# A change to a kernel

A Trainium2 kernel in raw Bass. Each change is traced through the code before it is run; then its result is given, and at the end why.

## The inputs

From the reference program:

~~~python
D_MODEL = 1024
BATCH = 1
SEQ = 256
DEPTH = 2
N_EVEN = (DEPTH + 1) // 2
N_ODD = DEPTH // 2
D_A = D_MODEL // 2
A_CONV = 3
D_B = D_MODEL // 2
POOL_WINDOWS = (2, 4, 8, 16)
POOL_GROUPS = len(POOL_WINDOWS)
POOL_GC = D_B // POOL_GROUPS
EV_IN = 3 * D_A + D_B
EV_MIX = D_A + D_B
D_C = D_MODEL // 2
HEAD_DIM = 64
H_C = D_C // HEAD_DIM
Q_BLOCK = 128
D_D = D_MODEL // 2
D_CONV = 31
OD_IN = 3 * D_C + H_C + 2 * D_D
OD_MIX = D_C + D_D
D_FF = int(math.ceil((8 * D_MODEL / 3) / 256) * 256)
ALPHA = (2.0 * DEPTH) ** 0.25
BETA = (8.0 * DEPTH) ** -0.25
LN_EPS = 1e-5
ATTN_HEADS = 8
ATTN_WIDTH = ATTN_HEADS * HEAD_DIM
GLA_HEADS = 4
GLA_DK = 64
GLA_DV = 128
GLA_K_WIDTH = GLA_HEADS * GLA_DK
GLA_V_WIDTH = GLA_HEADS * GLA_DV
GLA_GATE_RANK = 16
GLA_TAU = 16.0
GLA_CHUNK = 64
MIX_WIDTH = ATTN_WIDTH + GLA_V_WIDTH
IN_WIDTH = 3 * ATTN_WIDTH + 2 * GLA_K_WIDTH + 2 * GLA_V_WIDTH + GLA_GATE_RANK
D_FF_2 = -(-8 * D_MODEL // (3 * 256)) * 256
ROPE_THETA = 500000.0
def setup_inputs(seed=0):
    out = dict(first_inputs(seed))
    for name, value in second_inputs(seed + 1).items():
        if name != "x":
            out[name + "_2"] = value
    return out
def setup_inputs(seed=0):
    import zlib
    import numpy as np
    out = dict(_drawn_inputs(seed))
    spreads = {}
    factors = {'od_cn_b': 3.993}
    for name, (base, spread) in spreads.items():
        noise = np.random.default_rng([zlib.crc32(name.encode()), seed]).standard_normal(out[name].shape)
        drawn = base * np.exp(spread * noise) if base else spread * noise
        out[name] = __import__('jax').numpy.asarray(drawn.astype(out[name].dtype))
    for name, factor in factors.items():
        out[name] = (out[name] * factor).astype(out[name].dtype)
    return out
~~~

## The kernel

This version passes the check below. Parts that the changes do not touch are left out, as marked.

~~~python
from contextlib import ExitStack
import concourse.bass as bass
from concourse import mybir
ALU = mybir.AluOpType
ACT = mybir.ActivationFunctionType
AX_X = mybir.AxisListType.X
F32 = mybir.dt.float32
F32R = mybir.dt.float32r
I32 = mybir.dt.int32
P = 128
D = 1024
SEQ = 256
NT = SEQ // P
KD = D // P
CH = 512
# ... lines 16 to 18 left out
KF = D_FF // P
HALF = D // 2
DEPTH = 2
ALPHA = (2.0 * DEPTH) ** 0.25
LN_EPS = 1e-5
RMS_EPS = 1e-6
HEADS = 8
HD = 64
# ... lines 27 to 32 stand in the diff
GLA_H = 4
GLA_DK = 64
GLA_DV = 128
GLA_SCALE = GLA_DK ** -0.5
GLA_TAU = 16.0
DILATED = ((128, 1), (512, 4), (2048, 16))
WINDOWS = (2, 4, 8, 16)
PAD = 16
LAYERS = ("even", "odd", "hyb", "hyb")
# ... lines 42 to 47 left out
GATES = 8
TINY = {1: (0, GATES), 2: (GATES, RANK), 3: (GATES + RANK, RANK)}
TINY_W = GATES + 2 * RANK
LEVELS = (128, 64, 32, 16, 8, 4, 2, 1)
C_IDENT = 0
C_ONE = C_IDENT + P
C_CAUSAL = C_ONE + 1
C_DIL = C_CAUSAL + P
C_COS = C_DIL + 3 * P
# ... lines 57 to 63 stand in the diff
PARAMS = 16 * 7
N_RAW = 4
N_W = 12
LOOP = 3
def shape_constants():
    import numpy as np
# ... lines 70 to 83 left out
    for t in range(NT):
        c[:, C_COS + ROPE_HALF * t:C_COS + ROPE_HALF * (t + 1)] = np.cos(ang[P * t:P * (t + 1)])
        c[:, C_SIN + ROPE_HALF * t:C_SIN + ROPE_HALF * (t + 1)] = np.sin(ang[P * t:P * (t + 1)])
    for n, m in enumerate(LEVELS[1:]):
        blk = i // (2 * m)
        right = i // m % 2
        c[:, C_LEVEL + P * n:C_LEVEL + P * (n + 1)] = (
# ... lines 91 to 97 stand in the diff
    def at(self, layer, i):
        return self.layers.index(layer) * self.per + i + 1
class Chain:
    def __init__(self, eng, sem):
        self.eng, self.sem, self.n = eng, sem, 0
    def step(self, ins):
        self.n += 1
        ins.then_inc(self.sem, 1)
        return self.n
# ... lines 107 to 116 left out
def blocks_kernel(nc, a, out):
    ctx = ExitStack()
    with ctx:
        top = [1280]
        def place(name, shape, dt, at=None):
            size = 4
            for n in shape[1:]:
                size *= n
            if at is None:
                at = top[0]
                top[0] += (size + 31) // 32 * 32
            return nc.alloc_sbuf_tensor_at(name, list(shape), dt, offset=at), at
        raw, _ = place("raw", [P, N_RAW, 2 * CH], F32)
        w_hi, _ = place("w_hi", [P, N_W, 2 * CH], F32R)
        w_lo, _ = place("w_lo", [P, N_W, 2 * CH], F32R)
        x, _ = place("x", [P, NT, D], F32)
        a_hi, at_a = place("a_hi", [P, KD, SEQ], F32R)
        a_lo, _ = place("a_lo", [P, KD, SEQ], F32R)
        h_hi, at_h = place("h_hi", [P, KF, SEQ], F32R)
        h_lo, at_hl = place("h_lo", [P, KF, SEQ], F32R)
        rows, at_rows = place("rows", [P, 3, D], F32)
        nbuf, _ = place("nbuf", [P, D], F32)
        const, _ = place("const", [P, N_CONST], F32)
        pcol, _ = place("pcol", [P, 4, N_ROWS], F32)
        w_up, _ = place("w_up", [2 * RANK, 2, SEQ], F32)
        tiny_hi, _ = place("tiny_hi", [P, KD, GATES], F32R)
# ... lines 143 to 148 stand in the diff
        assert top[0] <= nc.SBUF_PARTITION_SIZE_BYTES, top[0]
        tiny_raw, _ = place("tiny_raw", [P, KD, TINY_W], F32, at_s)
        prow, _ = place("prow", [N_ROWS, HALF], F32, at_s + 4096)
        squares, _ = place("squares", [P, D], F32, at_s)
        Y_LO = KF - KD
        at_m = at_h + KD * SEQ * 4
        def scratch(name, shape, slot):
            return place(name, shape, F32, int(at_m + 4096 * slot))[0]
# ... lines 157 to 159 left out
        qT, _ = place("qT", [P, 4, SEQ], F32, at_hl + Y_LO * SEQ * 4)
        kT, _ = place("kT", [P, 4, SEQ], F32, at_h)
        p_v = scratch("p_v", [P, NT, CH], 2)
        y_tok = scratch("y_tok", [P, NT, CH], 6)
        N_PROBS = 4
        probs = late("probs", [P, N_PROBS, 3 * P], 0)
        probsT = late("probsT", [P, 2, 3 * P], 6144)
        o_bias, _ = place("o_bias", [P, HEADS, 3 * P], F32, at_rows + 4 * D)
# ... lines 168 to 176 left out
        e_pool = scratch("e_pool", [P, 4, SEQ], 5.75)
        e_y = scratch("e_y", [P, 4, SEQ], 0)
        e_u, _ = place("e_u", [P, 4, PAD + SEQ], F32, at_h)
        e_sA, _ = place("e_sA", [P, 4, PAD + SEQ], F32, at_hl + Y_LO * SEQ * 4)
        e_edge, _ = place("e_edge", [P, 4, PAD], F32, at_hl + (Y_LO + 5) * SEQ * 4)
# ... lines 182 to 194 stand in the diff
        g_qkT = scratch("g_qkT", [P, 4, SEQ], 3)
        g_v = scratch("g_v", [P, NT, CH], 4)
        g_r = scratch("g_r", [P, NT, CH], 5)
        g_o = scratch("g_o", [P, NT, CH], 0)
        g_z, _ = place("g_z", [P, 2, SEQ], F32, at_s)
        g_e, _ = place("g_e", [P, 2, SEQ], F32, at_s + 2048)
        g_b, _ = place("g_b", [P, 2, SEQ], F32, at_s + 4096)
        g_lowT, _ = place("g_lowT", [2 * RANK, SEQ], F32, at_s + 6400)
        g_x = scratch("g_x", [P, 2, 2, SEQ], 6)
        g_att, _ = place("g_att", [P, 2 * GLA_H, P], F32, at_h + 4 * SEQ * 4)
        g_far, _ = place("g_far", [P, GLA_H, P], F32, at_hl + (Y_LO + 4) * SEQ * 4)
        ident = const[:, C_IDENT:C_IDENT + P]
# ... lines 207 to 223 left out
        ps = ctx.enter_context(nc.psum_tensor("ps", [P, 8, CH], F32))
        acc, tb = ps[:, 0:4, :], ps[:, 4:8, :]
        IN_BANK = ((0, 2), (1, 3))
# ... lines 227 to 249 left out
        def sem(name):
            return ctx.enter_context(nc.semaphore(name))
# ... lines 252 to 254 left out
        def stage(name, per, layers=None):
            return Stage(sem(name), per, every if layers is None else layers)
        raw_in = [sem(f"raw_in{i}") for i in range(N_RAW)]
        x_in = [[sem(f"x_in{t}_{h}") for h in range(2)] for t in range(NT)]
        const_in, prow_in, params_in, rows_in, out_done = sem("const_in"), sem("prow_in"), sem("params_in"), sem("rows_in"), sem("out_done")
# ... lines 260 to 272 left out
        scaled2 = stage("scaled2", NT, [k for k in bounds if pre[k]])
        x_sum = stage("x_sum", NT, [k for k in bounds if pre[k]])
        x_ready = stage("x_ready", NT, bounds)
        act_step, dve_step, pool_step = sem("act_step"), sem("dve_step"), sem("pool_step")
        set_up, tiny_high, params_turned, params_out = sem("set_up"), sem("tiny_high"), sem("params_turned"), sem("params_out")
# ... lines 278 to 289 stand in the diff
        qk_turned, q_out, k_out = stage("qk_turned", 4, attn), stage("q_out", 2, attn), stage("k_out", 2, attn)
        logits, lows, weighed = stage("logits", HEADS, attn), stage("lows", HEADS, attn), stage("weighed", HEADS, attn)
        p_turned, attended = stage("p_turned", HEADS, attn), stage("attended", HEADS, attn)
        p_even, p_odd_a, p_odd_v = stage("p_even", HEADS // 2, attn), stage("p_odd_a", HEADS // 2, [1]), stage("p_odd_v", HEADS // 2, hyb)
        shared = stage("shared", NT, attn)
# ... lines 295 to 336 left out
        def tile_done(eng, t, l, phase, c=0):
            if t == 0:
                eng.wait_ge(acc_done, acc_at(l, phase, c))
            else:
                last = {"A": U_A[l] + 3, "B": U_B[l] + KD - 1, "C": U_C[l] + 3, "D": U_D[l] + KF - 1}[phase]
                eng.wait_ge(w_used, c * 4 + (last + 1) if phase in "AC" else last + 1)
# ... lines 343 to 410 left out
        def _(pe):
# ... lines 412 to 489 left out
            def turn_x(kk, t):
# ... lines 491 to 495 left out
                for h in range(2):
# ... lines 497 to 501 left out
                    tr.then_inc(x_turned.sem, 1)
            def turn_blocks(bank, src, col, st):
                for b in range(2):
                    for t in range(NT):
                        tr = nc.tensor.transpose(tb[:, bank, SEQ * b + P * t:SEQ * b + P * (t + 1)],
                                                 src[:, t, col + P * b:col + P * (b + 1)], ident)
                tr.then_inc(st.sem, 1)
            def turn_tile(bank, src, st):
                for b in range(4):
                    tr = nc.tensor.transpose(ps[:, bank, P * b:P * (b + 1)], src[:, P * b:P * (b + 1)], ident)
                tr.then_inc(st.sem, 1)
            def tiny(l, bank, st):
# ... lines 514 to 521 left out
                mm.then_inc(st.sem, 1)
            def low_rank(l, bank, st):
# ... lines 524 to 529 left out
                mm.then_inc(st.sem, 1)
            def even_hook(c, q):
                if (c, q) == (1, 3):
# ... lines 533 to 536 left out
                    tr.then_inc(params_turned, 1)
# ... lines 538 to 549 left out
            def even_rest():
# ... lines 551 to 553 left out
                for i in range(2):
                    for g in range(2 * i, 2 * i + 2):
                        mm = nc.tensor.matmul(tb[:, i, SEQ * (g % 2):SEQ * (g % 2 + 1)], w_grp[:, g, :], e_pool[:, g, :],
                                              start=True, stop=True)
                    mm.then_inc(e_turned.sem, 1)
# ... lines 559 to 569 left out
                out_units(0, range(1, KD), 1)
            def odd_hook(c, q):
                if (c, q) == (0, 2):
# ... lines 573 to 580 stand in the diff
                    turn_qk(1, 0)
                if (c, q) == (4, 1):
                    pe.wait_ge(a_out, out_at(1, 3, 1))
# ... lines 584 to 600 stand in the diff
                pe.wait_ge(shared.sem, shared.at(1, 1))
                out_units(1, range(3), 1)
                for t in range(NT):
# ... lines 604 to 610 left out
            def hyb_hook(l):
                def hook(c, q):
                    if (c, q) == (0, 2):
                        low_rank(l, 0, l_sum)
                    if (c, q) == (1, 1):
                        pe.wait_ge(l_out.sem, l_out.at(l, 0))
                        for b in range(2):
                            mm = nc.tensor.matmul(tb[:, 2, SEQ * b:SEQ * (b + 1)], w_up[:, l - 2, P * b:P * (b + 1)], g_lowT[:, :],
                                                  start=True, stop=True)
                        mm.then_inc(z_done.sem, 1)
# ... lines 621 to 634 left out
            def level(l, n):
# ... lines 636 to 652 left out
                mm.then_inc(g_pair.sem, 1)
# ... lines 654 to 667 left out
            def linear_values(l):
                pe.wait_ge(g_kept.sem, g_kept.at(l, NL))
                pe.wait_ge(a_out, out_at(l, NA[l] - 1, 1))
                for t in range(NT):
                    for h in range(GLA_H):
# ... lines 673 to 675 left out
                        mm = nc.tensor.matmul(acc[:, 1 + 2 * t, cols], g_att[:, kept_at(h, t), :], g_v[:, t, cols],
                                              start=(t == 0), stop=True)
                    mm.then_inc(g_done.sem, 1)
# ... lines 679 to 691 left out
            def head_turn(l, h):
# ... lines 693 to 695 left out
                for i in range(3):
                    tr = nc.tensor.transpose(tb[:, 2 + h % 2, P * i:P * (i + 1)], probs[:, h % N_PROBS, P * i:P * (i + 1)], ident)
                tr.then_inc(p_turned.sem, 1)
            def head_values(l, h):
                pe.wait_ge(p_out(l, h).sem, p_out(l, h).at(l, h // 2))
                cols = slice(HD * h, HD * (h + 1))
                pT = probsT[:, h % 2, :]
                nc.tensor.matmul(acc[:, 0, cols], pT[:, 0:P], p_v[:, 0, cols], start=True, stop=True)
# ... lines 704 to 714 stand in the diff
                if LAYERS[l] == "hyb":
                    pe.wait_ge(g_kept.sem, g_kept.at(l, NL))
                odd = LAYERS[l] == "odd"
# ... lines 718 to 724 stand in the diff
                head_turn(l, 0)
                head_turn(l, 1)
# ... lines 727 to 733 stand in the diff
                    head_values(l, 2 * j + 1)
                    if not odd and j == 2:
                        turn_y(l, g_normed, 0)
# ... lines 737 to 744 stand in the diff
                    pe.wait_ge(ready.sem, ready.at(l, t))
                    turn_tile(y_part(l, first + t)[2], src[:, t, :], y_turned)
            def turn_ffn(l, c, buf):
# ... lines 748 to 750 left out
                for b in range(2):
                    for t in range(NT):
                        tr = nc.tensor.transpose(tb[:, 0, SEQ * b + P * t:SEQ * b + P * (t + 1)],
                                                 glu[:, buf, t, P * b:P * (b + 1)], ident)
                tr.then_inc(h_turned.sem, 1)
# ... lines 756 to 786 left out
        def _(act):
            chain = Chain(act, act_step)
            fed = [0]
            def high(v):
# ... lines 791 to 793 left out
                nc.scalar.activation(w_hi[:, v.slot, :], raw[:, v.raw, :], ACT.Copy).then_inc(w_high, 1)
# ... lines 795 to 798 left out
            def x_split(kk, t, halves=(0, 1)):
                for h in halves:
                    act.wait_ge(x_turned.sem, x_turned.at(kk, 2 * t + h))
                    nc.scalar.activation(a_hi[:, 4 * h:4 * h + 4, P * t:P * (t + 1)],
                                         tb[:, h, :].rearrange("p (b n) -> p b n", b=4), ACT.Copy).then_inc(x_high.sem, 1)
# ... lines 804 to 843 left out
            def chunk_out(l, c, t):
# ... lines 845 to 854 left out
                nc.scalar.activation(dst, bank, f).then_inc(a_out, 1)
            def blocks(bank):
                return tb[:, bank, :].rearrange("p (b n) -> p b n", b=2)
            def even_step(c):
                if c == 1:
                    act.wait_ge(params_turned, 1)
                    nc.scalar.activation(pcol[:, :, :], tb[:, 3, 0:4 * N_ROWS].rearrange("p (b r) -> p b r", b=4),
                                         ACT.Copy).then_inc(params_out, 1)
                    act.wait_ge(e_turned.sem, e_turned.at(0, 1))
                    for i in range(2):
                        nc.scalar.activation(e_cT[:, 2 * i:2 * i + 2, :], blocks(i), ACT.Copy).then_inc(e_act.sem, 1)
                if c == 2:
                    for i in range(2):
                        act.wait_ge(e_turned.sem, e_turned.at(0, 4 + i))
                        nc.scalar.activation(e_u[:, 2 * i:2 * i + 2, PAD:], blocks(i), ACT.Copy).then_inc(e_act.sem, 1)
            def even_rest():
                for g in range(4):
                    act.wait_ge(e_turned.sem, e_turned.at(0, 6 + g // 2))
                    nc.scalar.activation(h_hi[:, 4 + g, :], tb[:, g // 2, SEQ * (g % 2):SEQ * (g % 2 + 1)], ACT.Copy,
                                         scale=pcol[:, g, R_PSCALE:R_PSCALE + 1]).then_inc(e_high.sem, 1)
                for i in range(2):
                    act.wait_ge(e_dve.sem, e_dve.at(0, 2 + i))
                    nc.scalar.activation(h_hi[:, 2 * i:2 * i + 2, :], e_y[:, 2 * i:2 * i + 2, :], ACT.Copy).then_inc(e_high.sem, 1)
# ... lines 878 to 880 left out
                nc.scalar.activation(low_w[:, :, :, 0, :], tiny_raw[:, :, GATES:].rearrange("p k (l r) -> p k l r", l=2),
                                     ACT.Copy).then_inc(tiny_high, 1)
            def odd_step(c, end):
                if c == 1:
                    act.wait_ge(o_fsum.sem, o_fsum.at(1, 0))
# ... lines 886 to 894 stand in the diff
                if c == 3:
                    q_part(1)
                feed(end)
# ... lines 898 to 904 stand in the diff
                act.wait_ge(ready.sem, ready.at(l, 0))
                chain.step(nc.scalar.activation(z_abs, z, ACT.Abs))
                chain.settle()
                chain.step(nc.scalar.activation(e, z_abs, ACT.Exp, scale=-1.0))
                chain.settle()
                nc.scalar.activation(soft, e, ACT.Ln, bias=1.0).then_inc(done.sem, 1)
            def odd_rest():
# ... lines 912 to 920 stand in the diff
                    for b in range(4):
                        ins = nc.scalar.activation(o_y[:, t, b, :], tb[:, t, P * b:P * (b + 1)], ACT.Silu,
                                                   scale=pcol[:, b, R_CNG:R_CNG + 1], bias=pcol[:, b, R_CNB:R_CNB + 1])
                        if b < 3:
                            chain.step(ins)
                    ins.then_inc(o_silu.sem, 1)
                    chain.settle()
                    act.wait_ge(o_silu.sem, o_silu.at(1, t))
                    nc.scalar.activation(h_hi[:, 4:8, P * t:P * (t + 1)], o_y[:, t, :, :], ACT.Copy).then_inc(y_high.sem, 1)
                feed(U_C[1] + 4)
            def hyb_step(l, c, end):
                if c == 0:
                    act.wait_ge(l_sum.sem, l_sum.at(l, 0))
                    nc.scalar.activation(g_lowT[:, :], tb[0:2 * RANK, 0, 0:SEQ], ACT.Copy).then_inc(l_out.sem, 1)
                    feed(end)
                    act.wait_ge(z_done.sem, z_done.at(l, 0))
                    for b in range(2):
                        col = 2 * (l - 2) + b
                        ins = nc.scalar.activation(g_z[:, b, :], tb[:, 2, SEQ * b:SEQ * (b + 1)], ACT.Identity,
                                                   bias=pcol[:, col, R_GLAB:R_GLAB + 1])
                        if b == 0:
                            chain.step(ins)
                    ins.then_inc(z_out.sem, 1)
                    chain.settle()
                    log_sigmoid_part(g_z[:, :, :], g_e[:, :, :], g_b[:, :, :], g_e[:, :, :], z_out, z_log, l)
                if c == 1:
                    for i in range(2):
                        act.wait_ge(gqk_turned.sem, gqk_turned.at(l, 1))
                        nc.scalar.activation(g_qkT[:, 2 * i:2 * i + 2, :], blocks(i), ACT.Copy,
                                             scale=GLA_SCALE if i == 0 else 1.0).then_inc(gqk_out.sem, 1)
# ... lines 951 to 956 left out
            def level_decay(l, n):
# ... lines 958 to 960 left out
                nc.scalar.activation(g_e[:, :, :], g_z[:, :, :], ACT.Exp, scale=1.0 / GLA_TAU).then_inc(g_exp.sem, 1)
# ... lines 962 to 970 left out
            def linear_squares(l):
                for t in range(NT):
                    act.wait_ge(g_done.sem, g_done.at(l, t))
                    for h in range(GLA_H):
                        ins = nc.scalar.activation(nbuf[:, CH * t + P * h:CH * t + P * (h + 1)],
                                                   acc[:, 1 + 2 * t, GLA_DV * h:GLA_DV * (h + 1)], ACT.Square,
                                                   accum_out=g_ssq[:, t, h:h + 1])
                ins.then_inc(g_spread.sem, 1)
            def q_part(l):
# ... lines 980 to 991 stand in the diff
                    nc.scalar.activation(kT[:, 2 * i:2 * i + 2, :], blocks(2 + i), ACT.Copy).then_inc(k_out.sem, 1)
            def turned_weights(l, h):
# ... lines 994 to 996 left out
                nc.scalar.activation(probsT[:, h % 2, :], tb[:, 2 + h % 2, 0:3 * P], ACT.Copy).then_inc(p_out(l, h).sem, 1)
            def weights(l, h):
                at = h % N_PROBS
                act.wait_ge(lows.sem, lows.at(l, h))
                for t, part in enumerate((slice(0, P), slice(P, 3 * P))):
                    ins = nc.scalar.activation(probs[:, at, part], probs[:, at, part], ACT.Exp, scale=-1.0,
                                               bias=low_of[:, at, t:t + 1], accum_out=total[:, t, h:h + 1])
                ins.then_inc(weighed.sem, 1)
            def attention(l):
                odd = LAYERS[l] == "odd"
                for j in range(HEADS // 2):
# ... lines 1008 to 1014 stand in the diff
                        split_y(l, (0,))
                    turned_weights(l, 2 * j)
                    if odd:
                        turned_weights(l, 2 * j + 1)
                if not odd:
                    split_y(l, (1,))
            def split_y(l, which):
                for i in which:
                    b, t, bank = y_part(l, i)
                    act.wait_ge(y_turned.sem, y_turned.at(l, i))
                    nc.scalar.activation(h_hi[:, b:b + 4, P * t:P * (t + 1)],
                                         ps[:, bank, :].rearrange("p (b n) -> p b n", b=4), ACT.Copy).then_inc(y_high.sem, 1)
# ... lines 1027 to 1031 left out
            def ffn_split(l, c):
                act.wait_ge(h_turned.sem, c + h_turned.at(l, 0))
                dst = h_hi[:, :, :].rearrange("p (c b) n -> p c b n", b=2)[:, c, :, :]
                nc.scalar.activation(dst, blocks(0), ACT.Copy).then_inc(h_high.sem, 1)
            params = [(prow[row:row + src.shape[0], :], src, prow_in) for row, src in (
                (R_EVCONV, a["ev_conv_w"][0]), (R_PSCALE, a["ev_pool_scale"]), (R_DW, a["od_dw_w"][0]), (R_DWB, a["od_dw_b"]),
                (R_CNG, a["od_cn_g"]), (R_CNB, a["od_cn_b"]), (R_GLAB, a["gla_b_gate_2"].rearrange("(o l) n -> o (l n)", o=1)))]
            params.append((const[:, P:N_CONST], a["shape_consts"][:, P:N_CONST], const_in))
            params.append((w_grp[:, :, :], a["ev_pool_w"][0].rearrange("g c d -> c g d"), params_in))
# ... lines 1041 to 1046 stand in the diff
            def load_params(n):
                for dst, src, landed in params[:n]:
                    act.dma_start(dst, src).then_inc(landed, 16)
                del params[:n]
# ... lines 1051 to 1113 left out
        def _(dve):
# ... lines 1115 to 1130 left out
            def boundary(k, t, units=0):
# ... lines 1132 to 1174 left out
                else:
# ... lines 1176 to 1183 left out
                    V.tensor_scalar(nbuf[:, :], nbuf[:, :], rstd2[:, t:t + 1], None, ALU.mult).then_inc(x_ready.sem, 1)
# ... lines 1185 to 1193 left out
            def blocks(bank):
                return tb[:, bank, :].rearrange("p (b n) -> p b n", b=2)
            def even_step(c):
                if c == 1:
                    for i in range(2):
                        dve.wait_ge(e_act.sem, e_act.at(0, i))
                        dve.wait_ge(e_turned.sem, e_turned.at(0, 3))
                        V.tensor_tensor(e_m[:, 2 * i:2 * i + 2, :], blocks(2 + i), e_cT[:, 2 * i:2 * i + 2, :], ALU.mult).then_inc(e_dve.sem, 1)
# ... lines 1202 to 1211 left out
                if c == 2:
# ... lines 1213 to 1225 left out
                    dve.wait_ge(const_in, 16 * 2)
# ... lines 1227 to 1233 left out
                    V.tensor_tensor(e_pool[:, :, 0:PAD], e_edge[:, :, :], e_u[:, :, PAD:2 * PAD], ALU.subtract).then_inc(e_pooled.sem, 1)
            def even_rest():
                for g in range(4):
                    dve.wait_ge(e_high.sem, e_high.at(0, 1 + 2 * (g // 2)))
                    V.scalar_tensor_tensor(h_lo[:, Y_LO + 4 + g, :], tb[:, g // 2, SEQ * (g % 2):SEQ * (g % 2 + 1)],
                                           pcol[:, g, R_PSCALE:R_PSCALE + 1], h_hi[:, 4 + g, :].bitcast(F32),
                                           ALU.mult, ALU.subtract).then_inc(e_low.sem, 1)
                feed(U_B[0] + 4)
                for i in range(2):
                    dve.wait_ge(e_turned.sem, e_turned.at(0, 8 + i))
                    V.tensor_tensor(e_y[:, 2 * i:2 * i + 2, :], blocks(2 + i), e_y[:, 2 * i:2 * i + 2, :], ALU.mult).then_inc(e_dve.sem, 1)
                for i in range(2):
                    dve.wait_ge(e_high.sem, e_high.at(0, 4 + i))
                    V.tensor_tensor(h_lo[:, Y_LO + 2 * i:Y_LO + 2 * i + 2, :], e_y[:, 2 * i:2 * i + 2, :],
                                    h_hi[:, 2 * i:2 * i + 2, :].bitcast(F32), ALU.subtract).then_inc(e_low.sem, 1)
                feed(U_C[0])
                dve.wait_ge(tiny_high, 1)
# ... lines 1251 to 1289 stand in the diff
                if c == 3:
                    feed(end)
                    convolve(7)
                if c == 4:
                    feed(end)
                    dve.wait_ge(const_in, 16 * 2)
                    dve.wait_ge(cum_spread, 16)
                    causal = const[:, C_CAUSAL:C_CAUSAL + P].unsqueeze(1).broadcast_to([P, HEADS, P])
                    chain.step(V.tensor_tensor(o_bias[:, :, 0:P], o_bias[:, :, P:2 * P], causal, ALU.add))
# ... lines 1299 to 1305 stand in the diff
                convolve(len(taps))
                for t in range(NT):
                    dve.wait_ge(o_back.sem, o_back.at(1, t))
                    chain.step(V.bn_stats(c_bn[:, t, :], tb[:, 2 + t, :]))
                    chain.settle()
                    V.bn_aggr(c_mv[:, t, :], c_bn[:, t, :]).then_inc(o_spread.sem, 1)
                for t in range(NT):
                    dve.wait_ge(o_scaled.sem, o_scaled.at(1, t))
                    dve.wait_ge(o_spread.sem, o_spread.at(1, t))
                    V.tensor_scalar(o_z[:, t, :], tb[:, 2 + t, :], c_mv[:, t, 0:1], c_rstd[:, t:t + 1], ALU.subtract,
                                    ALU.mult).then_inc(o_normed.sem, 1)
# ... lines 1317 to 1322 left out
            def rope(l):
# ... lines 1324 to 1334 left out
                V.tensor_tensor(x2, prod[:, 2], prod[:, 3], ALU.add).then_inc(roped.sem, 1)
# ... lines 1336 to 1433 left out
            def attention(l, beside):
                tile_done(dve, 1, l, "A", NA[l] - 1)
                for j in range(HEADS // 2):
                    head_lows(l, 2 * j)
                    head_lows(l, 2 * j + 1)
                    if LAYERS[l] == "hyb" and j:
                        turned_weights(l, 2 * j - 1)
                    beside(j)
                if LAYERS[l] == "hyb":
                    split_y(l, (0,))
                    turned_weights(l, HEADS - 1)
                    split_y(l, (1,))
# ... lines 1446 to 1566 left out
def kernel(**inputs):
    import concourse.bacc as bacc
    import numpy as np
    from concourse.bass_utils import run_bass_kernel_spmd
# ... lines 1571 to 1576 stand in the diff
    result = run_bass_kernel_spmd(nc, [arrays], core_ids=[0])
    return result.results[0]["out"]
~~~

## The check

Each version is built for the chip and then run in the instruction-level simulator with its race detector on. The run must end, and the outputs must be finite and agree with the reference within bounds. A version can fail by a data race, a semaphore race, a deadlock, NaN or inf, wrong values, a read of memory that it has not written, or a refusal by the build. The simulator fills memory that was never written with NaN and refuses most reads of bytes that still belong to an earlier tile.

## Change 1, to the kernel above

~~~diff
--- before.py
+++ after.py
@@ -27,6 +27,7 @@
 SCALE = HD ** -0.5
 MASKED = -1e30
 TAPS = 31
+QUADS = 8
 ROPE_HALF = 8
 ROPE_THETA = 500000.0
 RANK = 16
@@ -57,7 +58,8 @@
 C_SIN = C_COS + NT * ROPE_HALF
 C_LEVEL = C_SIN + NT * ROPE_HALF
 C_POOL = C_LEVEL + (len(LEVELS) - 1) * P
-N_CONST = C_POOL + len(WINDOWS) * PAD
+C_EYE = C_POOL + len(WINDOWS) * PAD
+N_CONST = C_EYE + 32
 R_EVCONV, R_PSCALE, R_DW, R_DWB, R_CNG, R_CNB, R_GLAB = 0, 3, 4, 35, 36, 37, 38
 N_ROWS = 39
 PROW = 16 * 7
@@ -91,7 +93,14 @@
             (blk[:, None] == blk[None, :]) & (right[:, None] == 0) & (right[None, :] == 1))
     for g, w in enumerate(WINDOWS):
         c[:, C_POOL + PAD * g:C_POOL + PAD * (g + 1)] = 1.0 / np.minimum(np.arange(PAD) + 1, w)
+    c[:, C_EYE:C_EYE + 32] = np.tile(np.eye(32), (4, 1))
     return c
+def tap_quads(taps):
+    import numpy as np
+    quads = np.zeros((4 * QUADS, HALF), np.float32)
+    quads[:TAPS] = taps
+    quads = quads.reshape(QUADS, 4, 4, 4, 32).transpose(1, 4, 2, 0, 3)
+    return np.ascontiguousarray(quads.reshape(P, 4, 4 * QUADS)[:, 2:].reshape(P, 2 * 4 * QUADS))
 class Stage:
     def __init__(self, sem, per, layers):
         self.sem, self.per, self.layers = sem, per, layers
@@ -143,6 +152,7 @@
         tiny_lo, _ = place("tiny_lo", [P, KD, GATES], F32R)
         low_w, _ = place("low_w", [P, KD, 2, 2, RANK], F32R)
         fbias, _ = place("fbias", [GATES, 1], F32)
+        quads, _ = place("quads", [P, 2, QUADS, 4], F32)
         stat, _ = place("stat", [P, 160], F32)
         silu, at_s = place("silu", [P, 2, NT, FC], F32)
         glu, _ = place("glu", [P, 2, NT, FC], F32)
@@ -182,13 +192,17 @@
         PADT = TAPS - 1
         o_d1 = scratch("o_d1", [P, NT, CH], 3)
         o_d2 = scratch("o_d2", [P, NT, CH], 4)
-        o_pad = scratch("o_pad", [P, 4, PADT + SEQ], 3)
-        o_acc = scratch("o_acc", [P, 4, SEQ], 5)
+        XW = SEQ + 4 * (QUADS - 1)
+        o_rep = (scratch("o_rep2", [P, NT, 4, 4, 32], 6), scratch("o_rep3", [P, NT, 4, 4, 32], 5))
+        o_pad = scratch("o_pad", [P, 2, PADT + SEQ], 4.125)
+        o_x = (scratch("o_x2", [P, 4, XW], 3), scratch("o_x3", [P, 4, XW], 5))
+        o_w = (place("o_w2", [P, QUADS, 4, 32], F32, at_h + 4 * SEQ * 4)[0],
+               place("o_w3", [P, QUADS, 4, 32], F32, at_hl + (Y_LO + 4) * SEQ * 4)[0])
+        o_acc = (*(scratch(f"o_acc{b}", [P, SEQ], 6.5 + b / 4) for b in range(2)),
+                 scratch("o_acc2", [P, SEQ], 4.6875), scratch("o_acc3", [P, SEQ], 6.125))
         o_z = late("o_z", [P, NT, CH], 6144)
         o_y = late("o_y", [P, NT, 4, P], 10240)
-        N_DIAG = 8
-        PAIR_TAPS = 6
-        o_diag = scratch("o_diag", [P, N_DIAG, P], 6)
+        FIRST_QUADS, PAIR_QUADS = 4, 3
         o_tok = scratch("o_tok", [P, NT, CH], 0)
         o_f, _ = place("o_f", [GATES, 4, SEQ], F32, at_s)
         g_pqk = scratch("g_pqk", [P, NT, CH], 3)
@@ -278,12 +292,13 @@
         tiny_done = sem("tiny_done")
         e_turned, e_act, e_dve = stage("e_turned", 10, [0]), stage("e_act", 4, [0]), stage("e_dve", 4, [0])
         e_pooled, e_high, e_low = stage("e_pooled", 1, [0]), stage("e_high", 6, [0]), stage("e_low", 6, [0])
-        o_gated, o_turned, o_padded = stage("o_gated", 1, [1]), stage("o_turned", 2, [1]), stage("o_padded", 2, [1])
+        o_gated, o_turned, o_padded = stage("o_gated", 3, [1]), stage("o_turned", 3, [1]), stage("o_padded", 1, [1])
         o_fsum, o_fbiased, o_fcum = (stage(n, 1, [1]) for n in ("o_fsum", "o_fbiased", "o_fcum"))
         o_soft = stage("o_soft", 1, [1])
         cum_kept, cum_spread = sem("cum_kept"), sem("cum_spread")
-        o_diagonal, o_tapped = stage("o_diagonal", TAPS, [1]), stage("o_tapped", TAPS, [1])
-        o_fourth = stage("o_fourth", 1, [1])
+        o_built, o_edged, o_quad = stage("o_built", 2, [1]), stage("o_edged", 2, [1]), stage("o_quad", 8, [1])
+        o_tapped, o_fourth = stage("o_tapped", 2, [1]), stage("o_fourth", 2, [1])
+        quads_in = sem("quads_in")
         o_conv, o_back, o_spread, o_scaled = stage("o_conv", 1, [1]), stage("o_back", NT, [1]), stage("o_spread", NT, [1]), stage("o_scaled", NT, [1])
         o_normed, o_silu = stage("o_normed", NT, [1]), stage("o_silu", NT, [1])
         roped = stage("roped", 1, hyb)
@@ -573,8 +588,15 @@
                     tiny(1, 2, o_fsum)
                 if (c, q) == (2, 0):
                     pe.wait_ge(o_gated.sem, o_gated.at(1, 0))
-                    for i in range(2):
-                        turn_blocks(i, o_d1, 2 * P * i, o_turned)
+                    turn_blocks(0, o_d1, 0, o_turned)
+                if (c, q) == (2, 1):
+                    pe.wait_ge(o_gated.sem, o_gated.at(1, 1))
+                    pe.wait_ge(o_fbiased.sem, o_fbiased.at(1, 0))
+                    turn_quads(2, 0)
+                if (c, q) == (2, 3):
+                    pe.wait_ge(o_gated.sem, o_gated.at(1, 2))
+                    pe.wait_ge(o_padded.sem, o_padded.at(1, 0))
+                    turn_quads(0, 1)
                 if (c, q) == (3, 2):
                     pe.wait_ge(o_fbiased.sem, o_fbiased.at(1, 0))
                     pe.wait_ge(a_out, out_at(1, 2, 1))
@@ -584,17 +606,15 @@
                     pe.wait_ge(q_out.sem, q_out.at(1, 1))
                     turn_qk(1, 1)
             def odd_rest():
-                for i in range(2):
-                    pe.wait_ge(o_padded.sem, o_padded.at(1, i))
                 attention(1)
                 turn_y(1, shared, 0)
                 pe.wait_ge(y_low.sem, y_low.at(1, 0))
                 out_units(1, range(2), 0)
                 pe.wait_ge(o_conv.sem, o_conv.at(1, 0))
-                pe.wait_ge(o_fourth.sem, o_fourth.at(1, 0))
+                pe.wait_ge(o_fourth.sem, o_fourth.at(1, 1))
                 for t in range(NT):
                     for b in range(4):
-                        tr = nc.tensor.transpose(tb[:, 2 + t, P * b:P * (b + 1)], o_acc[:, b, P * t:P * (t + 1)], ident)
+                        tr = nc.tensor.transpose(tb[:, 2 + t, P * b:P * (b + 1)], o_acc[b][:, P * t:P * (t + 1)], ident)
                     tr.then_inc(o_back.sem, 1)
                 out_units(1, range(2, 4), 0)
                 pe.wait_ge(y_low.sem, y_low.at(1, 1))
@@ -704,11 +724,24 @@
                 nc.tensor.matmul(acc[:, 2, cols], pT[:, P:2 * P], p_v[:, 0, cols], start=True, stop=False)
                 nc.tensor.matmul(acc[:, 2, cols], pT[:, 2 * P:3 * P], p_v[:, 1, cols], start=False,
                                  stop=True).then_inc(attended.sem, 1)
-            def fourth_block(taps):
-                for k in taps:
-                    pe.wait_ge(o_diagonal.sem, o_diagonal.at(1, k))
-                    nc.tensor.matmul(acc[:, 3, 0:SEQ], o_diag[:, k % N_DIAG, :], o_pad[:, 3, k:k + SEQ], start=(k == 0),
-                                     stop=(k == TAPS - 1)).then_inc(o_tapped.sem, 1)
+            def turn_quads(bank, i):
+                for g in range(4):
+                    for t in range(NT):
+                        tr = nc.tensor.transpose(tb[:, bank + g // 2, SEQ * (g % 2) + P * t:SEQ * (g % 2) + P * (t + 1)],
+                                                 o_rep[i][:, t, g, :, :].rearrange("p j c -> p (j c)"), ident)
+                tr.then_inc(o_turned.sem, 1)
+            def tap_quads_of(steps):
+                for step in steps:
+                    i, q = divmod(step, QUADS)
+                    if q == 0:
+                        pe.wait_ge(o_built.sem, o_built.at(1, i))
+                        pe.wait_ge(o_edged.sem, o_edged.at(1, i))
+                        pe.wait_ge(o_quad.sem, o_quad.at(1, 4 * i + 3))
+                    for g in range(4):
+                        mm = nc.tensor.matmul(acc[32 * g:32 * (g + 1), 1 + 2 * i, 0:SEQ], o_w[i][:, q, g, :],
+                                              o_x[i][:, g, 4 * q:4 * q + SEQ], start=(q == 0), stop=(q == QUADS - 1))
+                    if q == QUADS - 1:
+                        mm.then_inc(o_tapped.sem, 1)
             def attention(l):
                 pe.wait_ge(q_out.sem, q_out.at(l, 1))
                 pe.wait_ge(k_out.sem, k_out.at(l, 1))
@@ -718,7 +751,7 @@
                 pair_logits(l, 0)
                 if odd:
                     pe.wait_ge(a_out, out_at(l, NA[l] - 1, 1))
-                    fourth_block(range(PAIR_TAPS))
+                    tap_quads_of(range(FIRST_QUADS))
                 else:
                     linear_values(l)
                 pair_logits(l, 1)
@@ -727,7 +760,7 @@
                 for j in range(HEADS // 2):
                     last = j == HEADS // 2 - 1
                     if odd:
-                        fourth_block(range(PAIR_TAPS * (j + 1), PAIR_TAPS * (j + 1) + (3 if last else PAIR_TAPS)))
+                        tap_quads_of(range(FIRST_QUADS + PAIR_QUADS * j, FIRST_QUADS + PAIR_QUADS * (j + 1)))
                     head_values(l, 2 * j)
                     if j + 2 < HEADS // 2:
                         pair_logits(l, j + 2)
@@ -737,8 +770,6 @@
                     if not last:
                         head_turn(l, 2 * j + 2)
                         head_turn(l, 2 * j + 3)
-                if odd:
-                    fourth_block(range(PAIR_TAPS * (HEADS // 2) + 3, TAPS))
             def turn_y(l, ready, first):
                 src = g_o if ready is g_normed else o_tok if LAYERS[l] == "odd" else y_tok
                 for t in range(NT):
@@ -886,9 +917,10 @@
                     nc.scalar.activation(o_f[:, 0, :], tb[0:GATES, 2, 0:SEQ], ACT.Identity,
                                          bias=fbias[:, 0:1]).then_inc(o_fbiased.sem, 1)
                     log_sigmoid_part(o_f[:, 0], o_f[:, 1], o_f[:, 2], o_f[:, 3], o_fbiased, o_soft, 1)
-                    act.wait_ge(o_turned.sem, o_turned.at(1, 1))
-                    for i in range(2):
-                        nc.scalar.activation(o_pad[:, 2 * i:2 * i + 2, PADT:], blocks(i), ACT.Copy).then_inc(o_padded.sem, 1)
+                    act.wait_ge(o_turned.sem, o_turned.at(1, 0))
+                    act.wait_ge(o_gated.sem, o_gated.at(1, 2))
+                    nc.scalar.activation(o_pad[:, :, PADT:], blocks(0), ACT.Copy).then_inc(o_padded.sem, 1)
+                    spread_quads(0, 2)
                 if c == 2:
                     act.wait_ge(o_fcum.sem, o_fcum.at(1, 0))
                     act.dma_start(cum_rows, o_f[:, 1, :]).then_inc(cum_kept, 16)
@@ -898,7 +930,7 @@
                 if c == 2:
                     act.wait_ge(cum_kept, 16)
                     act.dma_start(o_bias[:, :, P:3 * P], cum_rows.partition_broadcast(P)).then_inc(cum_spread, 16)
-                    diagonals(range(N_DIAG))
+                    spread_quads(1, 0)
                 if c == 3:
                     k_part(1)
             def log_sigmoid_part(z, z_abs, e, soft, ready, done, l):
@@ -912,9 +944,10 @@
                 attention(1)
                 for slot, col, row in norm_rows(2)[1:]:
                     act.dma_start(rows[:, slot, col:col + row.shape[0]], row.partition_broadcast(P)).then_inc(rows_in, 16)
-                act.wait_ge(o_tapped.sem, o_tapped.at(1, TAPS - 1))
-                nc.scalar.activation(o_acc[:, 3, :], acc[:, 3, 0:SEQ], ACT.Identity,
-                                     bias=pcol[:, 3, R_DWB:R_DWB + 1]).then_inc(o_fourth.sem, 1)
+                for i in range(2):
+                    act.wait_ge(o_tapped.sem, o_tapped.at(1, i))
+                    nc.scalar.activation(o_acc[2 + i][:, :], acc[:, 1 + 2 * i, 0:SEQ], ACT.Identity,
+                                         bias=pcol[:, 2 + i, R_DWB:R_DWB + 1]).then_inc(o_fourth.sem, 1)
                 split_y(1, (0, 1))
                 for t in range(NT):
                     act.wait_ge(y_turned.sem, y_turned.at(1, 2 + t))
@@ -980,12 +1013,13 @@
                 for i in range(2):
                     act.wait_ge(qk_turned.sem, qk_turned.at(l, i))
                     nc.scalar.activation(qT[:, 2 * i:2 * i + 2, :], blocks(2 + i), ACT.Copy, scale=-SCALE).then_inc(q_out.sem, 1)
-            def diagonals(taps):
-                for k in taps:
-                    if k >= N_DIAG:
-                        act.wait_ge(o_tapped.sem, o_tapped.at(1, k - N_DIAG))
-                    nc.scalar.activation(o_diag[:, k % N_DIAG, :], ident, ACT.Copy,
-                                         scale=pcol[:, 3, R_DW + k:R_DW + k + 1]).then_inc(o_diagonal.sem, 1)
+            def spread_quads(i, bank):
+                act.wait_ge(o_turned.sem, o_turned.at(1, 1 + i))
+                turned = tb[:, bank:bank + 2, :].rearrange("p k (b n) -> p (k b) n", b=2)
+                for j in range(4):
+                    rows_j, n = slice(32 * j, 32 * (j + 1)), min(SEQ, XW - PADT + j)
+                    nc.scalar.activation(o_x[i][rows_j, :, PADT - j:PADT - j + n], turned[rows_j, :, 0:n],
+                                         ACT.Copy).then_inc(o_quad.sem, 1)
             def k_part(l):
                 for i in range(2):
                     act.wait_ge(qk_turned.sem, qk_turned.at(l, 2 + i))
@@ -1008,7 +1042,7 @@
                     weights(l, 2 * j)
                     weights(l, 2 * j + 1)
                     if odd:
-                        diagonals(range(PAIR_TAPS * j + N_DIAG, min(PAIR_TAPS * (j + 1) + N_DIAG, TAPS)))
+                        pass
                     elif j == 0:
                         linear_squares(l)
                     elif j == HEADS // 2 - 1:
@@ -1041,6 +1075,7 @@
             for l, col in ((1, OD_F), (2, HY_LOW), (3, HY_LOW)):
                 c0, w = TINY[l]
                 params.append((tiny_raw[:, :, c0:c0 + w], w_in(l)[:, col:col + w].rearrange("(k p) n -> p k n", p=P), params_in))
+            params.append((quads[:, :, :, :].rearrange("p b q g -> p (b q g)"), a["dw_quads"], quads_in))
             params.append((fbias[:, :], a["od_forget_b"].rearrange("o g -> g o"), params_in))
             for part in range(2):
                 params.append((w_up[RANK * part:RANK * (part + 1), :, :], a["gla_w_gate_up_2"].rearrange("l k n -> k l n"), params_in))
@@ -1251,39 +1286,63 @@
                 V.tensor_tensor(low_w[:, :, :, 1, :], tiny_raw[:, :, GATES:].rearrange("p k (l r) -> p k l r", l=2),
                                 low_w[:, :, :, 0, :].bitcast(F32), ALU.subtract)
                 V.tensor_tensor(tiny_lo[:, :, :], tiny_raw[:, :, 0:GATES], tiny_hi[:, :, :].bitcast(F32), ALU.subtract).then_inc(tiny_done, 1)
-            taps = [(k, b) for k in range(TAPS) for b in range(3)]
+            taps = [(k, b) for k in range(TAPS) for b in range(2)]
             tap_step = {}
             def convolve(n):
                 for _ in range(min(n, len(taps))):
                     k, b = taps.pop(0)
                     w, src = pcol[:, b, R_DW + k:R_DW + k + 1], o_pad[:, b, k:k + SEQ]
                     if k == 0:
-                        ins = V.tensor_scalar(o_acc[:, b, :], src, w, pcol[:, b, R_DWB:R_DWB + 1], ALU.mult, ALU.add)
+                        ins = V.tensor_scalar(o_acc[b][:, :], src, w, pcol[:, b, R_DWB:R_DWB + 1], ALU.mult, ALU.add)
                     else:
                         chain.settle(tap_step[b])
-                        ins = V.scalar_tensor_tensor(o_acc[:, b, :], src, w, o_acc[:, b, :], ALU.mult, ALU.add)
+                        ins = V.scalar_tensor_tensor(o_acc[b][:, :], src, w, o_acc[b][:, :], ALU.mult, ALU.add)
                     if taps:
                         tap_step[b] = chain.step(ins)
                     else:
                         ins.then_inc(o_conv.sem, 1)
+            def edges(i):
+                dve.wait_ge(o_turned.sem, o_turned.at(1, 2 * i))
+                for j in range(4):
+                    chain.step(V.memset(o_x[i][32 * j:32 * (j + 1), :, 0:PADT - j], 0.0))
+                V.memset(o_x[i][96:P, :, XW - 1:XW], 0.0).then_inc(o_edged.sem, 1)
             def odd_step(c, end):
                 if c == 1:
+                    dve.wait_ge(quads_in, 16)
+                    dve.wait_ge(const_in, 16 * 2)
+                    eye = const[:, C_EYE:C_EYE + 32].unsqueeze(1).broadcast_to([P, 4 * QUADS, 32])
+                    for i in range(2):
+                        V.tensor_tensor(o_w[i][:, :, :, :].rearrange("p q g c -> p (q g) c"), eye,
+                                        quads[:, i, :, :].rearrange("p q g -> p (q g)").unsqueeze(2).broadcast_to([P, 4 * QUADS, 32]),
+                                        ALU.mult).then_inc(o_built.sem, 1)
                     dve.wait_ge(a_out, out_at(1, 1, 1))
-                    V.tensor_tensor(o_d1[:, :, :], o_d1[:, :, :], o_d2[:, :, :], ALU.mult).then_inc(o_gated.sem, 1)
+                    V.tensor_tensor(o_d1[:, :, 0:2 * P], o_d1[:, :, 0:2 * P], o_d2[:, :, 0:2 * P], ALU.mult).then_inc(o_gated.sem, 1)
+                    for i in range(2):
+                        for t in range(NT):
+                            part = slice(P * (2 + i), P * (3 + i))
+                            four = [u[:, t, part].rearrange("p (g c) -> p g c", g=4).unsqueeze(2).broadcast_to([P, 4, 4, 32])
+                                    for u in (o_d1, o_d2)]
+                            ins = V.tensor_tensor(o_rep[i][:, t, :, :, :], four[0], four[1], ALU.mult)
+                            if t == 0:
+                                chain.step(ins)
+                        ins.then_inc(o_gated.sem, 1)
                     feed(end - 4)
                     dve.wait_ge(o_soft.sem, o_soft.at(1, 0))
                     chain.step(V.scalar_tensor_tensor(o_f[:, 0, :], o_f[:, 0, :], 0.0, o_f[:, 3, :], ALU.min, ALU.subtract))
                     chain.settle()
                     ones = const[0:GATES, C_ONE:C_ONE + 1].broadcast_to([GATES, SEQ])
                     V.tensor_tensor_scan(o_f[:, 1, :], ones, o_f[:, 0, :], 0.0, ALU.mult, ALU.add).then_inc(o_fcum.sem, 1)
-                    dve.wait_ge(o_turned.sem, o_turned.at(1, 1))
+                    dve.wait_ge(o_turned.sem, o_turned.at(1, 0))
+                    dve.wait_ge(o_gated.sem, o_gated.at(1, 2))
                     chain.step(V.memset(o_pad[:, :, 0:PADT], 0.0))
                     chain.settle()
-                    dve.wait_ge(o_padded.sem, o_padded.at(1, 1))
+                    edges(0)
+                    dve.wait_ge(o_padded.sem, o_padded.at(1, 0))
                     for _ in range(4):
-                        convolve(3)
+                        convolve(2)
                         feed(fed[0] + 1)
                 if c == 2:
+                    edges(1)
                     convolve(8)
                     feed(end)
                     convolve(8)
@@ -1299,7 +1358,7 @@
                     chain.step(V.tensor_tensor(o_bias[:, :, 2 * P:3 * P], o_bias[:, :, 2 * P:3 * P], causal, ALU.add))
                     chain.settle()
             def odd_rest():
-                attention(1, lambda j: convolve(12))
+                attention(1, lambda j: convolve(7))
                 share(1)
                 convolve(4)
                 split_y(1, (0, 1))
@@ -1571,6 +1630,7 @@
     nc = bacc.Bacc("TRN2", target_bir_lowering=False, num_devices=1, dynamic_dma_scratch_size=1024)
     arrays = {name: np.ascontiguousarray(inputs[name]) for name in INPUTS}
     arrays["shape_consts"] = shape_constants()
+    arrays["dw_quads"] = tap_quads(arrays["od_dw_w"][0])
     aps = {name: nc.dram_tensor(name, v.shape, mybir.dt.from_np(v.dtype), kind="ExternalInput").ap() for name, v in arrays.items()}
     out = nc.dram_tensor("out", (1, SEQ, D), F32, kind="ExternalOutput").ap()
     blocks_kernel(nc, aps, out)
~~~

### Trace

1. The diff, hunk by hunk.
- Constants: `QUADS = 8`, a 32-column `C_EYE` and host function `tap_quads`.
- SBUF: `quads` [P,2,8,4] is added. `o_rep`, `o_pad`, `o_x`, `o_w` and `o_acc` are placed in the scratch slots, and `o_diag` goes.
- Semaphores: `o_gated` 3, `o_turned` 3, `o_padded` 1, plus `o_built`, `o_edged`, `o_quad`, `o_tapped` 2, `o_fourth` 2 and `quads_in`.
- PE: `turn_blocks(0, ...)` at (2,0), `turn_quads(2, 0)` at (2,1) and `turn_quads(0, 1)` at (2,3). `tap_quads_of` writes acc banks 1 and 3.
- ACT: one `o_pad` copy, `spread_quads` twice, and two evacuations into `o_acc[2+i]`.
- DVE: builds `o_w`, gates, replicates, writes edges and convolves blocks 0 and 1.
- Host: a `dw_quads` input.

2. Tap arithmetic. `tap_quads` reshapes the 32 padded taps to (q, j, block, g, c) and transposes to (j, c, block, q, g), so partition 32j+c holds tap 4q+j of channel 32g+c. ACT writes `o_x[i][rows_j, :, PADT - j:...]`, so column s on rows j holds padded position s+j.
- The matmul reads columns 4q to 4q+255, which gives tap 4q+j.
- Last trip: q=7 reads to column 283, and XW = 256+28 = 284.
- Tap 31 has weight zero. The arithmetic is right.

3. Is every byte of `o_x` written?
- j=0: edges 0:30, then n=min(256,254)=254, ending at 284.
- j=1: from 29, n=255, ending at 284.
- j=2: from 28, n=256, ending at 284.
- j=3: from 27, n=256, ending at 283; column 283 comes from `V.memset(o_x[i][96:P, :, XW - 1:XW], 0.0)`.
Coverage is complete, and PE waits for `o_edged` and `o_quad.at(1, 4 * i + 3)`.

4. `quads` arrives under `quads_in`, waited to 16 before `o_w` is built; `C_EYE` lies in the const DMA range `P:N_CONST`, which DVE awaits through `const_in`. The `o_w` product has both SBUF inputs at partition 0. Each matmul writes 32 partitions starting at 32g, and the Trainium skill's PSUM page makes the zero region bank × quadrant, so the four `start` flags in one bank do not clear each other. These operands are legal.

5. Scratch bytes relative to `at_m`:
- `o_x2` 12288 to 16832; `o_pad` 16896 to 19184; `o_acc2` 19200 to 20224.
- `o_x3` 20480 to 25024; `o_acc3` 25088 to 26112.
- `o_acc0` 26624 to 27648; `o_acc1` 27648 to 28672.
- `o_d1` 12288 to 16384; `o_d2` 16384 to 20480.
- `o_rep3` 20480 to 24576; `o_rep2` 24576 to 28672.
The persistent set is disjoint, but it lies over staging buffers: `o_x2` over `o_d1` and the head of `o_d2`; `o_pad` and `o_acc2` over `o_d2`; `o_x3` over `o_rep3` and the head of `o_rep2`; `o_acc3` over the first half of `o_rep2`; `o_acc0` and `o_acc1` over the second half of `o_rep2`.

6. Can the new writes into `o_d1` or `o_d2` overtake readers? DVE is their reader for `o_rep`, signalled by `o_gated` index 2. PE reads `o_d1` at (2,0), signalled by `o_turned` index 0. Both DVE and ACT wait for both before touching `o_pad` or `o_x2`. This overlay closes.

7. Can `o_x3` overtake PE's reads of `o_rep3`? `edges(1)` waits `o_turned.at(1, 2)`, and `spread_quads(1, 0)` waits `o_turned.at(1, 1+1)`, the same third increment, which follows `turn_quads(0, 1)`. This overlay closes too.

8. Can `o_acc0` and `o_acc1` overtake PE's reads of `o_rep2`? `o_rep2` is [P,2,4,4,32], 2048 bytes per token tile. Tile t=1 occupies 26624 to 28672, exactly `o_acc0` plus `o_acc1`.
- Reader: `turn_quads(2, 0)` at (2,1), which ends with `o_turned` index 1, value two relative to the stage.
- Writer: `V.tensor_scalar(o_acc[b][:, :], src, w, ...)` in the first `convolve(2)`, b=0 then b=1.
- DVE's waits after producing `o_rep`, those of `feed(end - 4)` apart: `o_soft`, `o_turned.at(1, 0)`, its own `o_gated.at(1, 2)`, its own chain; then `edges(0)`, whose wait is `o_turned.at(1, 2 * i)` with i=0, again index 0; then `o_padded.at(1, 0)`.

9. Does `o_padded` carry the missing order? ACT writes it after `act.wait_ge(o_turned.sem, o_turned.at(1, 0))` and `o_gated.at(1, 2)`. The wait on `o_turned.at(1, 1)` is inside `spread_quads(0, 2)`, the next call, after `o_padded` has been incremented. So DVE can enter `convolve(2)` when PE has finished only the (2,0) transposes. PE's (2,1) transposes wait `o_gated.at(1, 1)` and `o_fbiased`, nothing that follows or precedes the convolution. The two are unordered: DVE writes bytes PE still has to read. A late PE would transpose partial sums into the third block's input.

10. PSUM in the same area. ACT reads tb 2 and 3 in `spread_quads(0, 2)`; PE reuses them in `turn_qk(1, 0)` after `a_out` of chunk 2. ACT increments that after its chunk 1 step, by the chunk order that DVE's `a_out, out_at(1, 1, 1)` wait suggests; the driving loop is left out. Bank 0 is rewritten at (2,3) only after `o_padded`. Bank 1 of acc is taken after the last `a_out`. The bank that `turn_y` uses is in left-out lines.

11. Could ACT's wait for (2,1) before its `feed(end)` hang? DVE's `feed(end - 4)` comes after `a_out(1,1,1)`, when eight units are used, so it does work only if end-4 exceeds 8. If that count is past unit 9 and ACT's step 0 fed to it, units 8 and 9 are ready and PE reaches (2,1). No hang is shown; the `end` values are left out.

12. `taps` now holds 62 entries. Step 1 does 8 and attention offers 4×7; `convolve(len(taps))` in `odd_rest` takes any remainder, so `o_conv` fires. PE's transposes wait `o_conv` and `o_fourth.at(1, 1)`.

13. Weighing. The one firm fault is the overlay of `o_acc[0]` and `o_acc[1]` on `o_rep2`'s second token tile: the convolution's start waits for `o_turned` index 0 where the reads end at index 1. The missing order holds on every schedule, so a race detector has grounds to report it whichever engine arrives first. Wrong values are only a possible consequence. A data race is forecast.

Verdict before the run: it fails with a data race (chance of passing: 5 in 100).

### Result

The version failed with a data race.

~~~text
RaceCondition: Single-core race (core 0)
WRITE(o_acc0_103) without proper synchronization with prior op READ(o_rep2_96) which is PE instruction #1362, but this WRITE is only synchronized with PE instructions through #1348.
Prior Instruction I-2770 :  PE Matmult out=[dt.float32@ps_set+3200:[[4096, 128], [1, 128]]] in=[dt.float32@const_59_set:[[1665, 128], [1, 128]], dt.float32@o_rep2_96_set+512:[[1024, 128], [1, 128]]] start_tensor_calc=True stop_tensor_calc=True is_transpose=True tile_size=(128, 128) tile_position=(0, 0) 
Current Instruction I-9334 : DVE TensorScalarPtr wait:S[o_padded]>=1 out=[dt.float32@o_acc0_103_set:[[256, 128], [1, 256]]] in=[dt.float32@o_pad_98_set:[[572, 128], [1, 256]], dt.float32@pcol_60_set+4:[[156, 128], [1, 1]], dt.float32@pcol_60_set+35:[[156, 128], [1, 1]]] op0=AluOpType.mult reverse0=False op1=AluOpType.add reverse1=False apply_transpose=False is_tensor_scalar_addr=False is_scalar_tensor_tensor=False is_tensor_tensor_scan=False negate_second_output=False  update:S[dve_step]++1
~~~

## Trying a fix

Steps 8 and 9 found this fault. The read `o_rep2_96_set+512` into `ps_set+3200` is the t=1, g=0 transpose of `turn_quads(2, 0)`, PE #1362. The write `o_acc0_103` waits `S[o_padded]>=1`, which orders PE only through #1348.

~~~diff
--- before.py
+++ after.py
@@ -1339,4 +1339,5 @@
                     edges(0)
                     dve.wait_ge(o_padded.sem, o_padded.at(1, 0))
+                    dve.wait_ge(o_turned.sem, o_turned.at(1, 1))
                     for _ in range(4):
                         convolve(2)
~~~

The second `o_turned` increment follows every read of `o_rep2`, so both `o_acc0` and `o_acc1` are ordered by one wait, with no new count or space. A deadlock is the new risk, but DVE has already signalled all of `o_gated` and ACT already takes the same wait before its next `feed(end)`, so it is unlikely. The larger risk is a second fault in left-out lines, such as the bank that `turn_y` uses. Chance of passing: 83 in 100.

The patched version passed the check.

The pass confirms the cause and the repair: the added wait puts both accumulator writes behind the last transpose that reads `o_rep2`. It cures the fault and keeps the whole change; it gives up the overlap of the first taps with those transposes. The forecast's doubt about the bank of `turn_y` rested on left-out lines, and no fault showed there. The patched version was not run on a chip.

## Why change 1 failed

The rule is in the Trainium skill's architecture overview: engines run independently, and unsynchronised access to the same memory is a real hazard. Before the change `o_acc` lay in slot 5, bytes 20480 to 24576 from `at_m`, clear of the odd layer's staging buffers `o_d1` and `o_d2`, so the first tap needed no order behind PE's reads of a staging buffer. On a chip PE could transpose partial sums into block 2's input (not run).

The trace in hindsight. The forecast was right, by the real cause. Steps 8 and 9 decided it: the bytes shared by the second tile and the two accumulators, and `o_padded` incremented before ACT waits for index 1.

At least two statements are false, and neither changes the verdict. Step 1 puts `o_w` in the scratch slots, but `place` sets `o_w2` at `at_h + 4 * SEQ * 4`, 4096 bytes below `at_m`, and `o_w3` from `at_hl`; step 5 leaves both out of its list. Step 9 says that PE's (2,1) waits name nothing that precedes the convolution, but DVE increments `o_gated` index 1 before it; that wait still leaves the transposes and the convolution's writes unordered.

Steps 10 and 11 leaned on left-out lines; the patched version's pass settles their doubts for the simulator.

To carry over. When a change lays an accumulator over a staging buffer read in several batches, check that the write is ordered behind the batch that reads those bytes, by the writer's own wait or through another engine. Through another engine's increment, the order behind the reader reaches only as far as what that engine had waited for before the increment.
